# A change to a kernel

A Trainium2 kernel in raw Bass. Each change is traced through the code before it is run; then its result is given, and at the end why.

## The inputs

From the reference program:

~~~python
D_MODEL = 2048
BATCH = 1
SEQ = 256
DEPTH = 1
N_META = 16
GRID_W = 64
ROW_WIN = 8
COL_WIN = 16
NA_HEAD_DIM = 64
NA_WIDTH = D_MODEL // 2
NA_HEADS = NA_WIDTH // NA_HEAD_DIM
SSM_WIDTH = D_MODEL // 2
SSM_GROUP = 16
SSM_GROUPS = SSM_WIDTH // SSM_GROUP
SSM_STATE = 64
DT_MIN = 1e-3
DT_MAX = 1e-1
D_FF = ((8 * D_MODEL // 3 + 255) // 256) * 256
CONV_W = 3
RMS_EPS = 1e-6
IN_SPLITS = [NA_WIDTH, 2 * NA_WIDTH, 3 * NA_WIDTH, 3 * NA_WIDTH + SSM_WIDTH,
             3 * NA_WIDTH + SSM_WIDTH + D_MODEL]
IN_COLS = 3 * NA_WIDTH + SSM_WIDTH + 2 * D_MODEL
kernel_name = "hybrid_natten_s5_convffn_encoder"
_drawn_inputs = setup_inputs
def setup_inputs(seed: int = 0) -> dict:
    key = jax.random.key(seed)
    ks = jax.random.split(key, 24)
    f32 = jnp.float32
    G, N, C = SSM_GROUPS, SSM_STATE, SSM_GROUP
    def nrm(k, shape, scale):
        return jax.random.normal(k, shape, f32) * scale
    n_idx = jnp.arange(N, dtype=f32)
    lam_re = -0.5 + 0.01 * jax.random.normal(ks[5], (DEPTH, 2, G, N), f32)
    lam_im = math.pi * n_idx + 0.01 * jax.random.normal(ks[6], (DEPTH, 2, G, N), f32)
    log_step = jax.random.uniform(ks[7], (DEPTH, 2, G), f32, math.log(DT_MIN), math.log(DT_MAX))
    b_scale = (2.0 * C) ** -0.5
    c_scale = (2.0 * N) ** -0.5
    return {
        "x": nrm(ks[0], (BATCH, SEQ, D_MODEL), 1.0),
        "meta_tokens": nrm(ks[1], (N_META, D_MODEL), 1.0),
        "norm1_g": 1.0 + nrm(ks[2], (DEPTH, D_MODEL), 0.02),
        "w_in": nrm(ks[3], (DEPTH, D_MODEL, IN_COLS), D_MODEL ** -0.5),
        "na_rpb": nrm(ks[4], (DEPTH, NA_HEADS, 2 * ROW_WIN - 1, 2 * COL_WIN - 1), 0.02),
        "ssm_lam_re": lam_re,
        "ssm_lam_im": lam_im,
        "ssm_log_step": log_step,
        "ssm_b_re": nrm(ks[8], (DEPTH, 2, G, N, C), b_scale),
        "ssm_b_im": nrm(ks[9], (DEPTH, 2, G, N, C), b_scale),
        "ssm_c_re": nrm(ks[10], (DEPTH, 2, G, C, N), c_scale),
        "ssm_c_im": nrm(ks[11], (DEPTH, 2, G, C, N), c_scale),
        "ssm_d": nrm(ks[12], (DEPTH, SSM_WIDTH), 1.0),
        "w_glu": nrm(ks[13], (DEPTH, SSM_WIDTH, SSM_WIDTH), SSM_WIDTH ** -0.5),
        "w_proj_na": nrm(ks[14], (DEPTH, NA_WIDTH, D_MODEL), NA_WIDTH ** -0.5),
        "w_proj_ssm": nrm(ks[15], (DEPTH, SSM_WIDTH, D_MODEL), SSM_WIDTH ** -0.5),
        "w_out": nrm(ks[16], (DEPTH, D_MODEL, D_MODEL), D_MODEL ** -0.5),
        "norm2_g": 1.0 + nrm(ks[17], (DEPTH, D_MODEL), 0.02),
        "w_up": nrm(ks[18], (DEPTH, D_MODEL, 2 * D_FF), D_MODEL ** -0.5),
        "conv_w": nrm(ks[19], (DEPTH, CONV_W, D_FF), CONV_W ** -0.5),
        "conv_b": nrm(ks[20], (DEPTH, D_FF), 0.01),
        "w_down": nrm(ks[21], (DEPTH, D_FF, D_MODEL), D_FF ** -0.5),
        "final_g": 1.0 + nrm(ks[22], (D_MODEL,), 0.02),
    }
def setup_inputs(seed=0):
    import zlib
    import numpy as np
    out = dict(_drawn_inputs(seed))
    spreads = {}
    factors = {'norm1_g': 8.0,
     'na_rpb': 23.808,
     'ssm_lam_re': 64.0,
     'ssm_lam_im': 27.286,
     'ssm_log_step': 25.911,
     'ssm_b_re': 39.76,
     'ssm_b_im': 39.432,
     'ssm_c_re': 39.392,
     'ssm_c_im': 39.568,
     'norm2_g': 3.647,
     'conv_b': 23.946,
     'final_g': 7.971}
    for name, (base, spread) in spreads.items():
        noise = np.random.default_rng([zlib.crc32(name.encode()), seed]).standard_normal(out[name].shape)
        drawn = base * np.exp(spread * noise) if base else spread * noise
        out[name] = __import__('jax').numpy.asarray(drawn.astype(out[name].dtype))
    for name, factor in factors.items():
        out[name] = (out[name] * factor).astype(out[name].dtype)
    return out
~~~

## The kernel

This version passes the check below. Parts that the changes do not touch are left out, as marked.

~~~python
import math
from contextlib import ExitStack
import numpy as np
import concourse.bass as bass
from concourse import mybir
D_MODEL = 2048
SEQ = 256
N_META = 16
GRID_W = 64
ROW_WIN = 8
COL_WIN = 16
DH = 64
HEADS = (D_MODEL // 2) // DH
HALF = D_MODEL // 2
GROUP = 16
GROUPS = HALF // GROUP
STATE = 64
D_FF = ((8 * D_MODEL // 3 + 255) // 256) * 256
# ... lines 19 to 21 left out
DIRS = 2
P = 128
L = N_META + SEQ
LIVE = N_META - 2
NL = L - LIVE
KT = D_MODEL // P
KH = HALF // P
FT = D_FF // P
DEPTH = 4
UNIT = 1024
CB = 256
HB = 512
UKT = UNIT // CB
X_PARTS = ((0, 2), (2, 4), (4, 8), (8, 12), (12, 16))
# ... lines 36 to 38 left out
CHUNK = 4
NCH = L // CHUNK
PAIRS = GROUPS // 2
GSLOTS = 3
WSLOTS = 2
PB = P // (2 * GROUP)
TG = P // GROUP
# ... lines 46 to 53 left out
WK = N_META + GRID_ROWS * KCOLS
NB = WK - P
KB = P // 2
KA = WK - KB
KEYS_A = (slice(0, KA), slice(KB, WK))
TWO_PI_HI = 6.28125
TWO_PI_MID = 0.0019350051879882812
# ... lines 61 to 67 stand in the diff
    ACT = mybir.ActivationFunctionType
    ALU = mybir.AluOpType
    AX = mybir.AxisListType
    ds = bass.ds
    q_d = nc.dram_tensor("q_scratch", [KH, P, SEQ], F, kind="Internal").ap()
    k_d = nc.dram_tensor("k_scratch", [KH, P, 2 * WK], F, kind="Internal").ap()
# ... lines 74 to 79 stand in the diff
        def sem(name):
            return ctx.enter_context(nc.semaphore(name))
        base = (nc.sbuf_base + 31) // 32 * 32
        cursor = [base]
        def keep(name, shape, dt=F):
            t = nc.alloc_sbuf_tensor_at(name, shape, dt, offset=cursor[0])
            cursor[0] += (int(np.prod(shape[1:])) * 4 + 31) // 32 * 32
# ... lines 87 to 101 left out
        ident = keep("ident", [P, P])
# ... lines 103 to 109 left out
        sgm = keep("half_signs", [P, 2])
        eye = keep("same_channel", [P, 2, GROUP])
        arena = (cursor[0] + 31) // 32 * 32
        def at(name, off, shape, dt=F):
            assert off % 32 == 0 and arena + off + int(np.prod(shape[1:])) * 4 <= nc.sbuf_usable_end, (name, off)
            return nc.alloc_sbuf_tensor_at(name, shape, dt, offset=arena + off)
        X = at("scan_states", 0, [P, NCH // 2, DIRS * GROUPS, 2])
        prm = at("params", 0, [P, 24, P])
        pw = at("powers", 12288, [P, CHUNK + 1, 2, P])
# ... lines 119 to 128 left out
        U2 = at("u_chunks", o_y + 8704, [P, PAIRS, NCH])
        R1 = at("b_states", 52736, [P, DIRS * GROUPS, GROUP])
        C1 = at("c_states", 60928, [P, DIRS * GROUPS, GROUP])
        C2 = at("c_swapped", 69120, [P, DIRS * GROUPS, GROUP])
        pwG1 = at("pow_out", 77312, [P, DIRS * GROUPS, CHUNK])
        pwG2 = at("pow_out_im", 79360, [P, DIRS * GROUPS, CHUNK])
        aa = at("chunk_step", 81408, [P, 2, DIRS * GROUPS])
# ... lines 136 to 147 stand in the diff
        yl = at("y_loaded", o_y, [P, KH, CHUNK, NCH])
        yT = at("y_ssm", 87744, [P, KH, L])
        anh = at("attn_hi", 44032, [P, KH, NL], R)
        anl = at("attn_lo", 44032 + 8256, [P, KH, NL], R)
        strip = nc.alloc_sbuf_tensor_at("lag_strip", [P, 2, LAGS, GROUP], F, offset=o_sq)
        qm = nc.alloc_sbuf_tensor_at("q_meta", [P, KH, 2], F, offset=o_sq + 896)
        km = nc.alloc_sbuf_tensor_at("k_meta", [P, KH, N_META], F, offset=o_sq + 960)
# ... lines 155 to 160 left out
        S = at("scores", 80128, [P, 4, WK])
# ... lines 162 to 184 left out
        ps = ctx.enter_context(nc.psum_tensor("ps", [P, 8, 512], F))
# ... lines 186 to 191 left out
        s_tab = [sem(f"state_tables_loaded_{n}") for n in "bc"]
# ... lines 193 to 216 left out
        s_u = sem("u_chunks_ready")
        s_kev = sem("qkv_block_copied")
        s_kst = [sem(f"qk_stored_{i}") for i in range(2)]
        s_vtd = sem("v_block_copied")
        s_vtp = sem("v_transposed")
# ... lines 222 to 229 stand in the diff
        s_scan = sem("scan_done")
        s_gm = sem("g_made")
        s_kps = sem("strip_summed")
        s_st = sem("strip_masked")
        s_yps = sem("y_summed")
# ... lines 235 to 328 left out
        def bias_load(eng, b):
            if b > 1:
                eng.wait_ge(s_bm, b - 1)
            eng.dma_start(bi[:, b % 2, :, :], near_bias[b]).then_inc(s_bl[b % 2], 16)
        @block.sync
        def _(sp):
            def x_load(n):
                first, last = X_PARTS[n]
                sp.dma_start(x0T[:, first:last, :], tokens[:, first:last, :]).then_inc(s_x[n], 16)
            def load(base_u, k, src):
                if isinstance(base_u, int) and base_u + k < DEPTH:
                    pass
                else:
                    sp.wait_ge(s_lo, base_u + (k - DEPTH + 1))
# ... lines 343 to 345 left out
                sp.dma_start(dst, src).then_inc(s_raw[k % DEPTH], 16)
# ... lines 347 to 360 left out
            first_load(5)
            x_load(4)
            first_load(6)
            first_load(7)
            sp.dma_start(prm[:, 0:3, :], ssm_params).then_inc(s_par, 16)
# ... lines 366 to 372 stand in the diff
                else:
                    for h in range(2):
                        sp.dma_start(swapped[64 * h:64 * h + 64, gs, :], src[64 - 64 * h:128 - 64 * h, gs, :])\
                          .then_inc(s_tab[n], 16)
            for k in range(8):
                load_in(U_U, 3 * HALF, 1, (k,))
# ... lines 379 to 386 stand in the diff
                if k == 0:
                    sp.wait_ge(s_ust, 16 * 4)
# ... lines 389 to 396 stand in the diff
                if 8 <= u < 12:
                    table_load(1, u - 8)
            for i in range(ITERS_IN):
                load_in(U_Q, 0, i)
            def y_store(t):
                sp.wait_ge(s_yge, t + 1)
                sp.dma_start(y_d[t, :, :, :, :, :].rearrange("b g j c n -> (g j c) b n"),
                             U2[:, PB * t:PB * (t + 1), :]).then_inc(s_yst[t % 2], 16)
            def y_load(t):
                sp.wait_ge(s_yst[t % 2], 16 * (t // 2 + 1))
                for j in range(CHUNK):
                    sp.dma_start(yl[:, t, j, :], y_d[t, :, :, j, :, :].rearrange("b g c n -> (b g) c n")).then_inc(s_yl, 16)
            for i in range(4):
                load_in(U_G, 4 * HALF, i)
            for t in range(KH):
# ... lines 412 to 415 left out
                if t == 2:
                    for n in range(2):
                        sp.wait_ge(s_kst[n], 16 * 8)
                        sp.wait_ge(s_vst[n], 16 * 4)
                    sp.wait_ge(s_gm, KH // 2)
# ... lines 421 to 423 left out
                elif t == 5:
                    sp.wait_ge(s_gm, KH)
# ... lines 426 to 446 left out
            with sp.Fori(0, FT // 4) as i:
                for k in range(16):
                    col = i * (2 * CB) + ((k // 8) * CB + (k % 8 // 4) * D_FF)
                    load(U_UP + 16 * i, k, kblock(w_up[0], col, k % 4))
            for half in range(2):
                with sp.Fori(0, FT // 4) as i:
                    for k in range(4):
                        src = w_down[0][ds(i * (4 * P) + k * P, P), half * UNIT:(half + 1) * UNIT]
                        load((U_DOWN + FT * half) + 4 * i, k, src)
            for h in range(2):
                sp.wait_ge(s_oc[h], 1)
                sp.dma_start(out[0, 0:P, h * HALF:(h + 1) * HALF], otok[:, 0, h * HALF:(h + 1) * HALF]).then_inc(s_out, 16)
            for c in range(2):
                for h in range(2):
                    sp.wait_ge(s_oc[h], c + 2)
                    sp.dma_start(out[0, P:SEQ, cols_of(h, c)], otok[:, 1, cols_of(h, c)]).then_inc(s_out, 16)
            sp.wait_ge(s_out, 96)
        def hi_unit(act, base_u, k):
# ... lines 465 to 467 left out
            act.activation(slot(whi, k), slot(raw, k), ACT.Copy).then_inc(s_hi, 1)
        def lo_unit(pool, base_u, k):
            pool.wait_ge(s_hi, base_u + (k + 1))
            pool.tensor_tensor(slot(wlo, k), slot(raw, k), slot(whi, k).bitcast(F), ALU.subtract).then_inc(s_lo, 1)
# ... lines 472 to 476 left out
        def _(pool):
# ... lines 478 to 515 left out
            def bias_reach(b):
# ... lines 517 to 519 left out
                for ht in range(4):
                    last = pool.tensor_tensor(
# ... lines 522 to 541 left out
        def _(act):
# ... lines 543 to 554 left out
            def x_hi(n):
                act.wait_ge(s_x[n], 16)
                for k in range(*X_PARTS[n]):
                    act.activation(hnh[:, k, :], x0T[:, k, :], ACT.Copy, scale=gains[:, k:k + 1]).then_inc(s_nh, 1)
# ... lines 559 to 602 left out
            def v_copy(i, k):
# ... lines 604 to 610 left out
                act.activation(vm[:, 4 * i + 2 * k:4 * i + 2 * k + 2, :].rearrange("p a b -> p (a b)"),
                               ps[0:N_META, b, 0:CB], ACT.Copy, scale=tsp[0:N_META, 0:1]).then_inc(s_vcp, 1)
            def v_store(i, k):
                act.wait_ge(s_vcp, 2 * i + (k + 1 + SEED))
                col = i * (2 * CB) + k * CB
                act.dma_start(v_d[:, :, col:col + CB].rearrange("h p c -> p h c"), vst[k][0:KA, 0:2, :]).then_inc(s_vst[k], 16)
                act.dma_start(o_d[:, col:col + CB], vst[k][:, 2, :]).then_inc(s_vst[k], 16)
            def v_blocks(i):
                for k in range(2):
# ... lines 620 to 624 left out
                    for h in range(2):
                        last = act.activation(window(stg[:, k, :, :], h), window_source(2 * k, h), ACT.Copy)
                    last.then_inc(s_vtd, 1)
# ... lines 628 to 630 left out
                    elif i:
                        v_copy(i - 1, 1)
                        v_store(i - 1, 1)
            for i in range(ITERS_IN):
                v_blocks(i)
            v_copy(ITERS_IN - 1, 1)
            def store_block(n):
# ... lines 638 to 657 stand in the diff
            act.wait_ge(s_pd, 1)
            for t in range(KH):
# ... lines 660 to 667 stand in the diff
                    hi_unit(act, U_K + DEPTH, 2 * t + 3)
            def q_copy(n):
                act.wait_ge(s_used, U_Q + 4 * (n + 1))
                act.wait_ge(s_kst[n % 2], 32 * (n // 2 + 2))
                banks = 2 * ((n + 1) % 2)
# ... lines 673 to 675 left out
                act.activation(qm[:, 2 * n:2 * n + 2, :], ps[:, banks:banks + 2, 0:2], ACT.Copy).then_inc(s_qev, 1)
# ... lines 677 to 679 left out
            def gate_copy(n):
                act.wait_ge(s_used, U_G + 4 * (n + 1))
                banks = 2 * ((n + 1) % 2)
                act.activation(gate_na[:, 2 * n:2 * n + 2, :], ps[:, banks:banks + 2, 0:NL], ACT.Copy).then_inc(s_ga, 1)
# ... lines 684 to 694 left out
            for t in range(KH):
                hi_unit(act, U_G + 4 * G_SCAN + DEPTH, t)
                act.wait_ge(s_yps, t + 1)
                act.activation(U2[:, PB * t:PB * (t + 1), :], ps[:, 4:4 + PB, 0:NCH], ACT.Gelu_apprx_tanh).then_inc(s_yge, 1)
            def att_exp(b):
                act.wait_ge(s_nm, b + 1 + SEED)
                for ht in range(4):
                    last = act.activation(S[:, ht, :], S[:, ht, :], ACT.Exp,
                                          bias=stat[:, 0, ht:ht + 1], accum_out=stat[:, 1, ht:ht + 1])
                last.then_inc(s_e, 1)
            def att_hi(b):
                act.wait_ge(s_pv, b + 1 + SEED)
                for t in range(2):
                    last = act.activation(by_query(anh[:, b, 2:NL])[:, t, :, :],
                                          ps[:, t, 2 * WK:2 * WK + P].rearrange("p (r c) -> p r c", c=QCOLS), ACT.Copy)
                last.then_inc(s_ah, 1)
# ... lines 711 to 713 left out
            def y_order():
# ... lines 715 to 717 left out
                act.activation(ygh[:, :, :], yT[:, :, LIVE:L], ACT.Copy).then_inc(s_ygh, 1)
# ... lines 719 to 733 left out
            act.activation(ptm[:, :], ps[0:N_META, 2, 0:2 * HEADS], ACT.Copy).then_inc(s_m6, 1)
# ... lines 735 to 739 left out
            for q in range(2):
# ... lines 741 to 755 left out
                for m in range(4):
                    act.wait_ge(s_z, 4 * q + m + 1)
                    act.activation(zh[:, 4 * q + m, :], mt[:, m, :], ACT.Copy).then_inc(s_zh, 1)
# ... lines 759 to 849 left out
        def _(dve):
            for seeded in (s_nl, s_g, s_nm, s_al, s_mx, s_h1, s_fm, s_fl):
                dve.sem_inc(seeded, SEED)
            def lo(unit):
                lo_unit(dve, U_U, unit)
# ... lines 855 to 879 left out
            def gate_block(gate, f, two_banks):
                dve.tensor_tensor(gate[:, f:f + 2, :], two_banks,
                                  rstd[:, LIVE:L].unsqueeze(1).to_broadcast([P, 2, NL]), ALU.mult).then_inc(s_g, 1)
            def u_block(n):
                dve.wait_ge(s_used, U_U + max(4 * (n + 1), 7 + n))
                bank = U_BANKS[n]
                src = ps[:, bank:bank + 2, 0:L].rearrange("p k (c j) -> p k j c", j=CHUNK)
                by = rstd[:, :].rearrange("p (c j) -> p j c", j=CHUNK).unsqueeze(1).to_broadcast([P, 2, CHUNK, NCH])
                dve.tensor_tensor(un[:, 2 * n:2 * n + 2, :, :], src, by, ALU.mult).then_inc(s_u, 1)
            def k_block(n):
# ... lines 890 to 897 left out
                dve.tensor_tensor(km[:, 2 * n:2 * n + 2, :], ps[:, 0:2, 0:N_META],
                                  rstd[:, 0:N_META].unsqueeze(1).to_broadcast([P, 2, N_META]), ALU.mult).then_inc(s_kev, 1)
            def norm(which, n):
                dve.wait_ge(s_ss, which + 1)
                dve.tensor_scalar(rstd[:, 0:n], ps[:, 6, 0:n], 1.0 / D_MODEL, EPS, ALU.mult, ALU.add).then_inc(s_var, 1)
# ... lines 903 to 906 left out
            def mul(o, a, b):
                dve.tensor_tensor(o, a, b, ALU.mult)
# ... lines 909 to 940 left out
            dve.tensor_scalar(v(10), v(5), 1.0 / (2 * math.pi), ROUND, ALU.mult, ALU.add).then_inc(s_pcp, 1)
# ... lines 942 to 954 left out
            dve.tensor_scalar(qsc[0:2, 2:3], ps[0:2, 7, 6:7], SCALE, None, ALU.mult).then_inc(s_tsp, 1)
# ... lines 956 to 961 left out
            mul(a1[0], v(6), v(10))
            mul(a1[1], v(6), v(8))
            dve.drain()
            cmul(a2, a1, a1, tmp)
            lo(17)
            cmul((pw[:, 3, 0, :], pw[:, 3, 1, :]), a2, a1, tmp)
# ... lines 968 to 973 stand in the diff
            mul(v(17), v(1), v(1))
            dve.drain()
            dve.tensor_tensor(v(16), v(16), v(17), ALU.add)
            mul(v(18), v(15), v(0))
            mul(v(19), a1[1], v(1))
            mul(v(20), a1[1], v(0))
            mul(v(21), v(15), v(1))
# ... lines 981 to 997 left out
            lo(22)
            mul(parts[2], w_re, q_im)
            mul(parts[3], w_im, q_re)
            dve.drain()
            dve.tensor_tensor(gq[:, 1:CHUNK, 0, :], parts[0], parts[1], ALU.subtract)
            dve.tensor_tensor(gq[:, 1:CHUNK, 1, :], parts[2], parts[3], ALU.add)
            dve.drain()
# ... lines 1005 to 1014 stand in the diff
            dve.tensor_scalar(aa[:, 1, :], pw[:, CHUNK, 1, :], sgm[:, 1:2], None, ALU.mult)
            dve.drain()
            dve.memset(X[:, 0, :, 0], 0.0).then_inc(s_pd, 1)
            dve.wait_ge(s_const, 2)
            for b in range(PB):
                rs = slice(32 * b, 32 * b + 32)
                dve.tensor_copy(eye[rs, :, :].rearrange("p g c -> p (g c)"), ident[rs, rs])
            shape = [P, DIRS, TG, CHUNK, GROUP]
            def by_tile(table, t):
# ... lines 1024 to 1026 left out
            def matrices(dst, pa, ta, pb, tb, t, pick):
                o = dst.rearrange("p d e (j c) -> p d e j c", c=GROUP)
                u = t1[:, :, :, :].rearrange("p d e (j c) -> p d e j c", c=GROUP)
                for d in range(DIRS):
                    mul(o[:, d], by_tile(pa, t)[:, d].unsqueeze(3).to_broadcast(shape[:1] + shape[2:]),
                        pick(ta, t)[:, d].unsqueeze(2).to_broadcast(shape[:1] + shape[2:]))
                    mul(u[:, d], by_tile(pb, t)[:, d].unsqueeze(3).to_broadcast(shape[:1] + shape[2:]),
                        pick(tb, t)[:, d].unsqueeze(2).to_broadcast(shape[:1] + shape[2:]))
# ... lines 1035 to 1052 stand in the diff
            w_make(1)
            lo(34)
            lo(35)
            def s_copy(t):
                dve.wait_ge(s_sps, t + 1)
                src = ps[:, 6:8, 0:PB * NCH].rearrange("p g (b n m) -> p g b n m", b=PB, m=2)[:, :, :, ::-1, ::-1]
                for m in range(2):
                    last = dve.tensor_copy(arriving(1, t, m), src[:, :, :, 0:NCH // 2 - m, m])
                last.then_inc(s_ssb, 1)
            for t in range(KH):
# ... lines 1063 to 1072 left out
                elif t == KH - 2:
                    dve.wait_ge(s_tab[1], 96)
# ... lines 1075 to 1092 left out
            dve.nop().then_inc(s_scan, 1)
            def strip_out(t):
# ... lines 1095 to 1100 left out
                same = strip[:, :, CHUNK - 1, :]
                dve.scalar_tensor_tensor(out=same, in0=eye[:, :, :], scalar=dcol[:, t:t + 1], in1=same,
                                         op0=ALU.mult, op1=ALU.add).then_inc(s_st, 1)
# ... lines 1104 to 1133 left out
            def att_scores(b):
# ... lines 1135 to 1139 left out
                for t in range(2):
                    last = dve.scalar_tensor_tensor(out=S[:, t:4:2, :], in0=ps[:, 0:2, WK * t:WK * (t + 1)],
# ... lines 1142 to 1145 left out
            def att_norm(b):
# ... lines 1147 to 1149 left out
                for ht in range(4):
                    last = dve.tensor_scalar(S[:, ht, :], S[:, ht, :], stat[:, 1, ht:ht + 1], None, ALU.mult)
# ... lines 1152 to 1158 left out
            def att_lo(b):
                dve.wait_ge(s_ah, b + 1)
                for t in range(2):
                    last = dve.tensor_tensor(by_query(anl[:, b, 2:NL])[:, t, :, :],
# ... lines 1163 to 1240 left out
            for i in range(4):
                for k in range(2):
                    dve.wait_ge(s_used, 8 * i + (U_OUT + 4 * (k + 1)))
                    for m in range(2):
                        h = xT[:, ds(4 * i + (2 * k + m), 1), LIVE:L].rearrange("p k n -> p (k n)")
                        last = dve.tensor_tensor(h, h, ps[:, 2 * k + m, 0:NL], ALU.add)
# ... lines 1247 to 1305 left out
            for t in range(2):
                h2_add(t, 1, 0)
                h2_gain(t, 1, 0)
                if t:
                    dve.wait_ge(s_dn, 4)
                    for half in range(2):
                        dve.tensor_tensor(htok[:, 1, cols_of(1, 1)][:, half_of(half)], otok[:, 1, cols_of(1, 1)][:, half_of(half)],
                                          ps[:, 7, half_of(half)], ALU.add).then_inc(s_h2, 1)
# ... lines 1314 to 1329 left out
        def _(pe):
            for seeded in (s_pv, s_vtp):
                pe.sem_inc(seeded, SEED)
            mm = nc.tensor.matmul
            def half_unit(base_u, k, q, units, m, xh, xl, lo, n, bank, by_tile=False):
                if m == 0:
                    pe.wait_ge(s_lo, base_u + (k + 1))
                for t in range(UKT):
# ... lines 1338 to 1345 left out
                    ins = mm(o, slot(wlo, k)[:, cols], xh[:, kt, lo:lo + n], start=False, stop=kt == units * UKT - 1)
                if m == 1:
                    ins.then_inc(s_used, 1)
# ... lines 1349 to 1367 left out
            def scale_sum():
                pe.wait_ge(s_xss, 4)
                mm(ps[:, 6, 0:L], ones[:, :], sq[:, 0, :], start=True, stop=True).then_inc(s_ss, 1)
            def scale_transposes():
# ... lines 1372 to 1379 left out
                nc.tensor.transpose(ps[0:2, 7, 6:7], prq[0:1, SEQ:SEQ + 2], ident[0:1, 0:1]).then_inc(s_ptp, 1)
# ... lines 1381 to 1383 left out
            def v_transposes(i, k):
# ... lines 1385 to 1389 left out
                for m in range(2):
                    for t in range(2):
                        first = WK * t + KB * t
                        nc.tensor.transpose(ps[0:KA, b, t * CB + m * P:t * CB + (m + 1) * P],
                                            stg[:, k % 2, m, first:first + KA], ident[:, :])
                    ins = nc.tensor.transpose(ps[:, b + 1, m * P:(m + 1) * P], stg[:, k % 2, m, KA:KA + P], ident[:, :])
                ins.then_inc(s_vtp, 1)
            def v_blocks(i, start):
                for k in range(2):
                    if start and k:
                        pe.wait_ge(s_u, 4)
                    pe.wait_ge(s_vtd, 2 * i + (k - 1 + SEED))
# ... lines 1402 to 1424 stand in the diff
                for d in range(DIRS):
# ... lines 1426 to 1438 stand in the diff
            for t in range(KH):
                chunk_in(t)
                if t + 1 < KH:
# ... lines 1442 to 1450 stand in the diff
                elif n:
                    pe.wait_ge(s_qev, n - 1)
                product(U_Q, 4 * n, 4, hnh, hnl, LIVE, NL, (2 * ((n + 1) % 2), 2 * ((n + 1) % 2) + 1))
            for n in range(G_SCAN):
                if n < 2:
                    pe.wait_ge(s_qev, 3 + n)
                else:
# ... lines 1458 to 1463 stand in the diff
                for d in (1, 0):
                    for b in range(PB):
                        o = ps[32 * b:32 * b + 32, 2, 0:2 * LAGS * GROUP].rearrange("p (g s) -> p g s", g=2)
                        first = (CHUNK - 1) * GROUP * (1 - d)
                        ins = mm(o[:, :, first:first + CHUNK * GROUP],
                                 R1[:, GROUPS * d + TG * t + 2 * b:GROUPS * d + TG * t + 2 * b + 2, :].rearrange("p g c -> p (g c)"),
                                 Gn[:, t % GSLOTS, d, 2 * b:2 * b + 2, :], start=d == 1, stop=d == 0, skip_group_check=True)
                ins.then_inc(s_kps, 1)
            def chunk_out(t):
# ... lines 1473 to 1481 left out
                for j in range(CHUNK):
                    for b in range(PB):
                        rs = slice(32 * b, 32 * b + 32)
                        for g in range(2):
                            ins = mm(ps[64 * g:64 * g + 64, 4 + b, 0:NCH],
                                     strip[rs, g, CHUNK - 1 - j:2 * CHUNK - 1 - j, :].rearrange("p l c -> p (l c)"),
                                     un[rs, t, j, :], start=False, stop=j == CHUNK - 1, skip_group_check=True)
                ins.then_inc(s_yps, 1)
# ... lines 1490 to 1511 left out
            def meta_scores():
                pe.wait_ge(s_yge, KH)
                for h in range(HEADS):
                    b, hh = h // 2, h % 2
                    hs = slice(DH * hh, DH * (hh + 1))
                    ins = mm(ps[0:2, 4 + hh, b * N_META:(b + 1) * N_META], qm[hs, b, :], km[hs, b, :], start=True, stop=True)
                ins.then_inc(s_m1, 1)
            def scores(b):
# ... lines 1520 to 1523 left out
                for t in range(2):
                    for hh in range(2):
                        hs = slice(DH * hh, DH * (hh + 1))
                        ins = mm(ps[:, hh, WK * t:WK * (t + 1)], qs[hs, j, t * P:(t + 1) * P],
                                 ks[hs, j, WK * t:WK * (t + 1)], start=True, stop=True)
                ins.then_inc(s_qk, 1)
            def probs_t(b):
# ... lines 1531 to 1536 left out
                for hh in range(2):
                    first = 2 * WK * hh + KA
                    ins = nc.tensor.transpose(ps[:, 5, P * hh:P * (hh + 1)], joint[:, first:first + P], ident[:, :])
                ins.then_inc(s_ptps, 1)
            def values(b):
# ... lines 1542 to 1544 left out
                for part in range(2):
                    for t in range(2):
                        other = slice(KB * t, KB * (t + 1))
                        for hh in range(2):
                            hs = slice(DH * hh, DH * (hh + 1))
                            o = ps[hs, t, 2 * WK:2 * WK + P]
                            if part == 0:
                                col = slice(P * (2 * hh + t), P * (2 * hh + t + 1))
                                mm(o, va[0:KA, j, t, hs], PA[0:KA, col], start=True, stop=False, skip_group_check=True)
                            else:
                                ins = mm(o, vb[other, j, hs], PB2[other, P * hh:P * (hh + 1)], start=False, stop=True,
# ... lines 1556 to 1579 left out
            for h in range(HEADS):
                b, hh = h // 2, h % 2
                ins = nc.tensor.transpose(ps[0:N_META, 2, 2 * h:2 * h + 2], sm[:, hh, b, :], ident[0:2, 0:2])
# ... lines 1583 to 1586 left out
            for h in range(HEADS):
                b, hh = h // 2, h % 2
                hs = slice(DH * hh, DH * (hh + 1))
                ins = mm(ps[hs, 3, 2 * b:2 * b + 2], vm[:, b, hs], ptm[:, 2 * h:2 * h + 2], start=True, stop=True)
# ... lines 1591 to 1613 left out
            def norm_sum():
                pe.wait_ge(s_sqa, KT)
                mm(ps[:, 6, 0:NL], ones[:, :], sqj[:, 0:NL], start=True, stop=True).then_inc(s_ss, 1)
# ... lines 1617 to 1632 left out
            def h1_transposes(h):
                for t in range(2):
                    for c in range(2):
                        for k in range(4):
                            ins = nc.tensor.transpose(ps[:, 4 + 2 * t + c, k * P:(k + 1) * P],
                                                      xT[:, 8 * h + 4 * c + k, N_META + t * P:N_META + (t + 1) * P], ident[:, :])
                        ins.then_inc(s_ht, 1)
            pe.wait_ge(s_fm, FT - 2 + SEED)
            for kt in range(FT):
                pe.wait_ge(s_lo, U_DOWN + kt + 1)
                pe.wait_ge(s_fl, kt + 1 + SEED)
                for t in range(2):
                    for c in range(2):
                        ins = down(0, kt, t, c)
                ins.then_inc(s_used, 1)
# ... lines 1648 to 1654 left out
            for kt in range(FT - DEPTH):
                pe.wait_ge(s_lo, U_DOWN + FT + kt + 1)
                for t in range(2):
                    for c in range(2):
                        ins = down(1, kt, t, c)
                ins.then_inc(s_used, 1)
            for kt in range(FT - DEPTH, FT):
                pe.wait_ge(s_lo, U_DOWN + FT + kt + 1)
                for c in range(2):
                    ins = down(1, kt, 0, c)
                    if kt == FT - 1:
                        ins.then_inc(s_dn, 1)
            for c in range(2):
                for kt in range(FT - DEPTH, FT):
                    ins = down(1, kt, 1, c)
                ins.then_inc(s_dn, 1)
# ... lines 1671 to 1673 left out
def _near_bias(rpb):
# ... lines 1675 to 1682 left out
    return np.stack(by_half, axis=4).reshape(HEADS // 2, P, 4, GRID_ROWS * KCOLS)
def layouts(inputs):
    a = {name: np.asarray(inputs[name]) for name in inputs}
    tokens = np.concatenate([a["meta_tokens"], a["x"][0]], axis=0)
    lam_step = [a["ssm_lam_re"][0], a["ssm_lam_im"][0],
                np.broadcast_to(a["ssm_log_step"][0][:, :, None], (DIRS, GROUPS, STATE))]
    by_state = np.stack([v.transpose(2, 0, 1).reshape(STATE, DIRS * GROUPS) for v in lam_step], axis=1)
# ... lines 1690 to 1695 stand in the diff
        "ssm_params": np.concatenate([by_state, by_state], axis=0),
        "skip_cols": _by_partition(a["ssm_d"][0]),
# ... lines 1698 to 1703 stand in the diff
    for name in _WEIGHTS:
        out[name] = a[name]
    return {name: np.ascontiguousarray(v) for name, v in out.items()}
def kernel(**inputs):
    import numpy as _np
# ... lines 1709 to 1720 left out
~~~

## The check

Each version is built for the chip and then run in the instruction-level simulator with its race detector on. The run must end, and the outputs must be finite and agree with the reference within bounds. A version can fail by a data race, a semaphore race, a deadlock, NaN or inf, wrong values, a read of memory that it has not written, or a refusal by the build. The simulator fills memory that was never written with NaN and refuses most reads of bytes that still belong to an earlier tile.

## Change 1, to the kernel above

~~~diff
--- before.py
+++ after.py
@@ -61,7 +61,7 @@
 TWO_PI_LO = 2 * math.pi - TWO_PI_HI - TWO_PI_MID
 ROUND = 1.5 * 2 ** 23
 PI_BELOW = 3.1415925
-def encoder_block(nc, tokens, gain_cols, ssm_params, skip_cols, conv_cols, b_rows, c_rows, near_bias, w_in, w_glu,
+def encoder_block(nc, tokens, gain_cols, ssm_params, skip_cols, conv_cols, b_rows, b_cols, c_rows, near_bias, w_in, w_glu,
                   w_proj_na, w_proj_ssm, w_out, w_up, w_down, final_g, out):
     F = mybir.dt.float32
     R = mybir.dt.float32r
@@ -74,6 +74,7 @@
     v_d = nc.dram_tensor("v_scratch", [2, KA, HALF], F, kind="Internal").ap()
     o_d = nc.dram_tensor("v_other_scratch", [P, HALF], F, kind="Internal").ap()
     u_d = nc.dram_tensor("u_scratch", [KH, P, CHUNK, NCH], F, kind="Internal").ap()
+    p_d = nc.dram_tensor("power_scratch", [KH, DIRS, PB, 2 * CHUNK, P], F, kind="Internal").ap()
     y_d = nc.dram_tensor("y_scratch", [KH, PB, 2, CHUNK, GROUP, NCH], F, kind="Internal").ap()
     ctx = ExitStack()
     with ctx:
@@ -136,12 +137,11 @@
         dcol = at("d_columns", 82432, [P, KH])
         gmask = at("group_mask", 82560, [P, 2, LAGS, GROUP])
         t1 = at("t1", 83456, [P, DIRS, TG, CHUNK * GROUP])
-        R2 = at("b_swapped", 87552, [P, DIRS * GROUPS, GROUP])
-        pwW1 = at("pow_in", 95744, [P, DIRS * GROUPS, CHUNK])
-        pwW2 = at("pow_in_im", 97792, [P, DIRS * GROUPS, CHUNK])
         xsq = (tr, at("x_squares", o_y + 8704, [P, DEPTH, L]))
-        Wn = at("w_nat", 99840, [P, WSLOTS, DIRS, TG, CHUNK * GROUP])
-        WT = at("w_tr", 108032, [P, DIRS, PB, P])
+        BT = at("b_by_channel", 87552, [P, WSLOTS, DIRS, PB, 2, STATE])
+        PT = at("powers_by_channel", 95744, [P, WSLOTS, DIRS, PB, 2, STATE])
+        WT = at("w_in_states", 103936, [P, WSLOTS, DIRS, PB, 2, STATE])
+        pst = at("powers_by_group", 95744, [P, CHUNK, 2, STATE])
         stg = at("qkv_stage", 112128, [P, 2, 2, 2 * WK])
         Gn = at("g_nat", 87552, [P, GSLOTS, DIRS, TG, CHUNK * GROUP])
         gate_na = at("gate_na", 101888, [P, KT, NL])
@@ -222,8 +222,12 @@
         s_vcp = sem("v_copied")
         s_vst = [sem(f"v_stored_{i}") for i in range(2)]
         s_wm = sem("w_made")
-        s_wtp = sem("w_transposed")
-        s_wts = sem("w_copied")
+        s_pwk = sem("powers_known")
+        s_pwt = sem("powers_transposed")
+        s_pwc = sem("powers_copied")
+        s_pws = sem("powers_stored")
+        s_bt = [sem(f"b_by_channel_loaded_{n}") for n in range(WSLOTS)]
+        s_pt = [sem(f"powers_by_channel_loaded_{n}") for n in range(WSLOTS)]
         s_sps = sem("chunk_inputs_summed")
         s_ssa = sem("chunk_inputs_copied_fwd")
         s_ssb = sem("chunk_inputs_copied_bwd")
@@ -366,7 +370,7 @@
             sp.dma_start(dcol[:, :], skip_cols).then_inc(s_par, 16)
             sp.dma_start(cvw[:, :], conv_cols).then_inc(s_par, 16)
             def table_load(n, piece):
-                same, swapped, src = ((R1, R2, b_rows), (C1, C2, c_rows))[n]
+                same, swapped, src = ((R1, None, b_rows), (C1, C2, c_rows))[n]
                 gs = slice(GROUPS * (piece % 2), GROUPS * (piece % 2 + 1))
                 if piece < 2:
                     sp.dma_start(same[:, gs, :], src[:, gs, :]).then_inc(s_tab[n], 16)
@@ -379,8 +383,16 @@
                 if k == 4:
                     sp.wait_ge(s_nl, KT + SEED)
                     sp.wait_ge(s_xsq, 4)
-                if k >= 4:
+                if 4 <= k < 6:
                     table_load(0, k - 4)
+            def w_load(t):
+                n = t % WSLOTS
+                if t >= WSLOTS:
+                    sp.wait_ge(s_wm, t - WSLOTS + 1)
+                sp.dma_start(BT[:, n, :, :, :, :].rearrange("p d b r n -> p (d b r n)"), b_cols[t]).then_inc(s_bt[n], 16)
+                for q in range(2 * CHUNK):
+                    sp.dma_start(PT[GROUP * q:GROUP * (q + 1), n, :, :, :, :].rearrange("p d b r n -> p (d b) (r n)"),
+                                 p_d[t, :, :, q, :].rearrange("d b x -> (d b) x").unsqueeze(0).to_broadcast([GROUP, DIRS * PB, P])).then_inc(s_pt[n], 16)
             load_in(U_V, 2 * HALF, 0)
             for k in range(8):
                 load_in(U_V, 2 * HALF, 1, (k,))
@@ -389,8 +401,20 @@
                 g, j = k // CHUNK, k % CHUNK
                 sp.dma_start(U2[64 * g + GROUP * j:64 * g + GROUP * (j + 1), :, :],
                              u_d[:, :, j, :].rearrange("k (b g c) n -> g c (k b) n", b=PB, g=2)[g]).then_inc(s_u2, 16)
+            sp.wait_ge(s_pwc, 1)
+            for t in range(KH):
+                for d in range(DIRS):
+                    sp.dma_start(p_d[t, d, :, :, :].rearrange("b (g j) x -> (b g) (j x)", g=2),
+                                 pst[64 * d + TG * t:64 * d + TG * (t + 1), :, :, :].rearrange("p j r n -> p (j r n)"))\
+                      .then_inc(s_pws, 16)
             for u in range(16):
                 load_in(U_K, HALF, u // 8, (u % 8,))
+                if u == 0:
+                    sp.wait_ge(s_pws, 16 * DIRS * KH)
+                if u < 2:
+                    w_load(u)
+                elif u % 2 == 1 and u < 15:
+                    w_load((u + 1) // 2)
                 if u == 8:
                     for n in range(2):
                         sp.wait_ge(s_vst[n], 16 * 4)
@@ -638,20 +662,12 @@
                 act.wait_ge(s_kev, n + 1)
                 for m in range(2):
                     act.dma_start(k_d[2 * n + m, :, :], stg[:, n % 2, m, :]).then_inc(s_kst[n % 2], 16)
-            def wt_copy(t):
-                act.wait_ge(s_wtp, t + 1)
-                if t:
-                    act.wait_ge(s_sps, t)
-                for d in range(DIRS):
-                    last = act.activation(WT[:, d, :, :].rearrange("p b s -> p (b s)"), ps[:, 2 + d, :], ACT.Copy)
-                last.then_inc(s_wts, 1)
             def s_copy(t):
                 act.wait_ge(s_sps, t + 1)
                 src = ps[:, 4:6, 0:PB * NCH].rearrange("p g (b n m) -> p g b n m", b=PB, m=2)
                 for m in range(2):
                     last = act.activation(arriving(0, t, m), src[:, :, :, 0:NCH // 2 - m, m], ACT.Copy)
                 last.then_inc(s_ssa, 1)
-            wt_copy(0)
             v_store(ITERS_IN - 1, 1)
             hi_unit(act, U_K + DEPTH, 0)
             hi_unit(act, U_K + DEPTH, 1)
@@ -660,8 +676,6 @@
                 s_copy(t)
                 if 2 * t + 2 < 16:
                     hi_unit(act, U_K + DEPTH, 2 * t + 2)
-                if t + 1 < KH:
-                    wt_copy(t + 1)
                 if t % 2 == 1:
                     store_block(t // 2)
                 if 2 * t + 3 < 16:
@@ -968,6 +982,7 @@
             u_block(3)
             lo(18)
             cmul((pw[:, 4, 0, :], pw[:, 4, 1, :]), a2, a2, tmp)
+            dve.nop().then_inc(s_pwk, 1)
             lo(19)
             dve.tensor_scalar(v(15), a1[0], 1.0, None, ALU.subtract)
             mul(v(16), v(0), v(0))
@@ -1005,10 +1020,7 @@
             for d in range(DIRS):
                 lo(23 + d)
                 dq = slice(GROUPS * d, GROUPS * (d + 1))
-                kin = pw[:, 1:CHUNK + 1, :, dq] if d else pw[:, CHUNK:0:-1, :, dq]
                 kout = gq[:, CHUNK - 1::-1, :, dq] if d else gq[:, :, :, dq]
-                dve.tensor_copy(pwW1[:, dq, :], kin[:, :, 0, :].rearrange("p k q -> p q k"))
-                dve.tensor_scalar(pwW2[:, dq, :], kin[:, :, 1, :].rearrange("p k q -> p q k"), sgm[:, 0:1], None, ALU.mult)
                 dve.tensor_scalar(pwG1[:, dq, :], kout[:, :, 0, :].rearrange("p k q -> p q k"), sgm[:, 1:2], None, ALU.mult)
                 dve.tensor_scalar(pwG2[:, dq, :], kout[:, :, 1, :].rearrange("p k q -> p q k"), -1.0, None, ALU.mult)
             dve.tensor_copy(aa[:, 0, :], pw[:, CHUNK, 0, :])
@@ -1035,18 +1047,37 @@
                 dve.drain()
                 return dve.tensor_tensor(dst, dst, t1[:, :, :, :], ALU.add)
             def w_make(t):
+                n = t % WSLOTS
+                dve.wait_ge(s_bt[n], 16 * (t // WSLOTS + 1))
+                dve.wait_ge(s_pt[n], 16 * 2 * CHUNK * (t // WSLOTS + 1))
                 if t >= WSLOTS:
-                    dve.wait_ge(s_wtp, t - WSLOTS + 1)
-                matrices(Wn[:, t % WSLOTS, :, :, :], pwW1, R1, pwW2, R2, t, by_tile).then_inc(s_wm, 1)
+                    dve.wait_ge(s_sps, t - WSLOTS + 1)
+                flat = lambda table: table[:, n, :, :, :, :].rearrange("p d b r n -> p (d b) r n")
+                by_re, by_im = (flat(PT)[:, :, r:r + 1, :].to_broadcast([P, DIRS * PB, 2, STATE]) for r in range(2))
+                part = t1[:, :, :, :].rearrange("p d e (r n) -> p (d e r n)", n=STATE)\
+                    .rearrange("p (q r n) -> p q r n", r=2, n=STATE)
+                mul(flat(WT), by_re, flat(BT))
+                mul(part, by_im, flat(BT)[:, :, ::-1, :])
+                dve.drain()
+                dve.tensor_tensor(flat(WT)[:, :, 0, :], flat(WT)[:, :, 0, :], part[:, :, 0, :], ALU.subtract)
+                dve.tensor_tensor(flat(WT)[:, :, 1, :], flat(WT)[:, :, 1, :], part[:, :, 1, :], ALU.add).then_inc(s_wm, 1)
                 dve.drain()
             def g_make(t):
                 if t >= GSLOTS:
                     dve.wait_ge(s_yps, t - GSLOTS + 1)
                 matrices(Gn[:, t % GSLOTS, :, :, :], pwG1, C1, pwG2, C2, t, tile_of).then_inc(s_gm, 1)
                 dve.drain()
-            for n in range(25, 32):
+            lo(25)
+            lo(26)
+            dve.wait_ge(s_pwt, 1)
+            upper = [ps[:, 5 + 2 * h, CB:2 * CB].rearrange("p (k x) -> p k x", k=2) for h in range(2)]
+            by_j = pst[:, :, :, :].rearrange("p j r n -> p j (r n)")
+            for h in range(2):
+                dve.tensor_copy(by_j[64:128, 2 * h:2 * h + 2, :], upper[h][64:128])
+                last = dve.tensor_copy(by_j[0:64, 2 - 2 * h:4 - 2 * h, :], upper[h][0:64, ::-1, :])
+            last.then_inc(s_pwc, 1)
+            for n in range(27, 32):
                 lo(n)
-            dve.wait_ge(s_tab[0], 96)
             w_make(0)
             lo(32)
             lo(33)
@@ -1402,23 +1433,23 @@
                     product(U_V + 8 * i, 4 * k, 4, hnh, hnl, 0, L, (2 * k, 2 * k + 1))
                     if k or not start:
                         v_transposes(i, k - 1)
+            def power_transposes():
+                pe.wait_ge(s_pwk, 1)
+                for k in range(CHUNK):
+                    for r in range(2):
+                        col = CB + P * (k % 2) + STATE * r
+                        ins = nc.tensor.transpose(ps[:, 5 + 2 * (k // 2), col:col + STATE], pw[0:STATE, 1 + k, r, :],
+                                                  ident[0:STATE, 0:STATE])
+                ins.then_inc(s_pwt, 1)
             v_blocks(0, True)
+            power_transposes()
             with pe.Fori(1, ITERS_IN) as i:
                 v_blocks(i, False)
             def dense(u, xlo, n, banks):
                 for m in range(2):
                     half_unit(U_U, u, u % 4, 4, m, hnh, hnl, xlo, n, banks + m)
-            def w_trans(t):
+            def chunk_in(t):
                 pe.wait_ge(s_wm, t + 1)
-                if t:
-                    pe.wait_ge(s_wts, t)
-                for d in range(DIRS):
-                    for b in range(PB):
-                        ins = nc.tensor.transpose(ps[:, 2 + d, P * b:P * (b + 1)],
-                                                  Wn[:, t % WSLOTS, d, 2 * b:2 * b + 2, :].rearrange("p g s -> p (g s)"), ident[:, :])
-                ins.then_inc(s_wtp, 1)
-            def chunk_in(t):
-                pe.wait_ge(s_wts, t + 1)
                 if t:
                     pe.wait_ge(s_ssa, t)
                     pe.wait_ge(s_ssb, t)
@@ -1426,13 +1457,12 @@
                     for b in range(PB):
                         for g in range(2):
                             hs = slice(64 * g, 64 * g + 64)
-                            ins = mm(ps[:, 4 + 2 * d + g, NCH * b:NCH * (b + 1)], WT[hs, d, b, :], U2[hs, PB * t + b, :],
+                            ins = mm(ps[:, 4 + 2 * d + g, NCH * b:NCH * (b + 1)], WT[hs, t % WSLOTS, d, b, :, :].rearrange("p r n -> p (r n)"), U2[hs, PB * t + b, :],
                                      start=True, stop=True)
                 ins.then_inc(s_sps, 1)
             pe.wait_ge(s_vtd, 3 + SEED)
             dense(U_K, 0, L, 0)
             v_transposes(ITERS_IN - 1, 1)
-            w_trans(0)
             dense(U_K + 1, 0, L, 0)
             pe.wait_ge(s_vcp, 4 + SEED)
             pe.wait_ge(s_u2, 16 * 8)
@@ -1442,9 +1472,7 @@
                     if t % 2 == 1:
                         pe.wait_ge(s_kev, (t + 1) // 2)
                     dense(U_K + 2 * t + 2, 0, L, 0)
-                    w_trans(t + 1)
                     dense(U_K + 2 * t + 3, 0, L, 0)
-            pe.wait_ge(s_wts, KH)
             for n in range(4):
                 if n == 1:
                     pe.wait_ge(s_kev, 4)
@@ -1458,6 +1486,7 @@
                     pe.wait_ge(s_ga, n - 1)
                 product(U_G, 4 * n, 4, hnh, hnl, LIVE, NL, (2 * ((n + 1) % 2), 2 * ((n + 1) % 2) + 1))
             def kernels(t):
+                pe.wait_ge(s_tab[0], 32)
                 pe.wait_ge(s_gm, t + 1)
                 if t:
                     pe.wait_ge(s_st, t)
@@ -1690,6 +1719,9 @@
     b = [v[0].transpose(2, 0, 1, 3).reshape(STATE, DIRS * GROUPS, GROUP) for v in (a["ssm_b_re"], a["ssm_b_im"])]
     c = [v[0].transpose(3, 0, 1, 2).reshape(STATE, DIRS, KH, GROUPS // KH, GROUP).transpose(0, 2, 1, 3, 4)
          .reshape(STATE, DIRS * GROUPS, GROUP) for v in (a["ssm_c_re"], a["ssm_c_im"])]
+    b_cols = np.stack([a["ssm_b_re"][0], a["ssm_b_im"][0]]).reshape(2, DIRS, KH, PB, 2, STATE, GROUP)
+    b_cols = np.broadcast_to(b_cols.transpose(2, 4, 6, 1, 3, 0, 5)[:, :, None],
+                             (KH, 2, CHUNK, GROUP, DIRS, PB, 2, STATE))
     out = {
         "tokens": tokens.T.reshape(KT, P, L).transpose(1, 0, 2),
         "gain_cols": np.concatenate([_by_partition(a["norm1_g"][0]), _by_partition(a["norm2_g"][0])], axis=1),
@@ -1698,6 +1730,7 @@
         "conv_cols": np.concatenate([_by_partition(a["conv_w"][0, n]) for n in range(CONV_W)]
                                     + [_by_partition(a["conv_b"][0])], axis=1),
         "b_rows": np.concatenate(b, axis=0),
+        "b_cols": b_cols.reshape(KH, P, DIRS * PB * 2 * STATE),
         "c_rows": np.concatenate(c, axis=0),
         "near_bias": _near_bias(a["na_rpb"][0]),
     }
~~~

### Trace

1. Hunks in order.
- Signature: new input `b_cols`.
- New DRAM tensor `p_d` [8, 2, 4, 8, 128].
- SBUF: `R2`, `pwW1`, `pwW2`, `Wn` go; `BT` at 87552, `PT` at 95744, `WT` at 103936, each [P, 2, 2, 4, 2, 64]; `pst` at 95744.
- Semaphores: `s_wtp`, `s_wts` go; `s_pwk`, `s_pwt`, `s_pwc`, `s_pws`, `s_bt`, `s_pt` come.
- SP: `table_load(0, ·)` only for pieces 0 and 1; `w_load`; 16 stores of `pst` into `p_d`; `w_load` calls in the `u` loop.
- ACT: `wt_copy` and its calls go.
- DVE: `dve.nop().then_inc(s_pwk, 1)` after the fourth power; `pwW` writes go; new `w_make`; copies from banks 5 and 7 into `pst`; the wait on `s_tab[0]` goes.
- PE: `power_transposes` into banks 5 and 7, columns 256:512; `w_trans` goes; `chunk_in` reads `WT` by slot; `s_wts` wait goes; `kernels` waits `s_tab[0]` at 32.
- Host: `b_cols` layout.

2. Space. Each table holds 2·2·4·2·64 = 2048 floats = 8192 B. `BT` covers 87552–95744, `PT` 95744–103936, `WT` 103936–112128, and `stg` starts at 112128. The end equals the old one (108032 + 4096). `pst` is 512 floats = 2048 B at 95744–97792, inside `PT` slot 0.

3. Are the powers complete when PE reads them? `power_transposes` reads `pw[0:STATE, 1 + k, r, :]` for k = 0..3, so powers 1 to 4, after `pe.wait_ge(s_pwk, 1)`. The last writer is `cmul((pw[:, 4, 0, :], pw[:, 4, 1, :]), a2, a2, tmp)`, and the increment rides on `dve.nop()`. The Trainium skill, "PSUM — Partial Sum Buffer", states that a nop is a sequencer instruction, fires once earlier instructions are dispatched, and is no completion signal; only a drain waits for the engine to go idle. The body of `cmul` is left out. Printed callers chain `cmul(a2, a1, a1, tmp)`, `lo(17)`, `cmul(pw3, a2, a1, tmp)` with no drain between, and `a2` is read by the second; that reliance suggests a closing drain inside `cmul`, but the printed lines do not show it. The point stays open.

4. Bank 5, PE write against earlier readers. `v_transposes(i, k)` writes banks `b` and `b + 1`; the line setting `b` is left out. `product` in `v_blocks` uses banks 0 to 3, so the transposes sit in 4 to 7: `ps[0:KA, b, 0:512]` and `ps[:, b + 1, 0:256]`. The new transposes take columns 256:512 of banks 5 and 7, the halves left free if `b` is 4 or 6. With `ITERS_IN` = 2 (`s_vtd, 3 + SEED`, `s_vcp, 4 + SEED`), `v_blocks(0, True)` runs k = 0 without a transpose, then k = 1 with `v_transposes(0, 0)`, which fills one pair of banks and increments `s_vtp`. ACT's `v_copy(0, 0)` then reads that pair: bank `b` is printed (`ps[0:N_META, b, 0:CB]`), and `vst[k][:, 2, :]` stored to `o_d` can only come from bank `b + 1`, all 128 partitions.

5. PE's next instructions are `pe.wait_ge(s_pwk, 1)` and eight transposes, four into bank 5 and four into bank 7, all 128 partitions. The only wait is on `s_pwk`, a DVE signal raised after `lo(18)`. Units: U takes 16 (0–15), V follows from 16; `lo(18)` waits `s_hi` at 19, an ACT event early in the first V block, well before `v_copy(0, 0)`, which needs the products of units 16–19 and their copy. No wait on `s_vcp` that covers `v_copy(0, 0)` stands before `power_transposes`. So ACT's read of bank `b + 1`, columns 0:256, and PE's write of the same bank, columns 256:512, are unordered, whichever of 5 or 7 that bank is. The same page of the Trainium skill reports that a different address in the same bank and quadrant still collides, and rules to guard by bank, not by address. PE starts the power transposes right behind the `s_vtp` increment that releases ACT, so the two accesses also fall close in time. This is a bank conflict that nothing orders.

6. DVE's read of banks 5 and 7. `dve.wait_ge(s_pwt, 1)` orders the four `tensor_copy` calls after the power transposes. PE goes on into `v_blocks(1, False)`: `v_transposes(1, -1)` at k = 0 and `v_transposes(1, 0)` at k = 1 write both bank pairs. Nothing on PE waits for `s_pwc`. The DVE copies sit between `lo(26)` and `lo(27)`. `v_transposes(1, -1)` follows the product of units 24–27, which needs `s_lo` at 28, raised by `lo(27)` after the copies; DVE's queue is strict FIFO, so PE's later writes come after them. ACT is another matter: `v_copy(0, 0)` reads its bank pair around this time, and `lo(26)` only proves `s_hi` at 27. Whether that hi step follows `v_copy(0, 0)` on ACT lies in omitted lines; a second possible conflict, ACT read against DVE read.

7. `pst` contents. Transposes give partition = 64·d + group, columns (k%2, r, state). For h = 0, partitions 64:128 get j = 0, 1 from powers 1, 2; partitions 0:64 get j = 2, 3 from powers 2, 1. For h = 1: j = 2, 3 from powers 3, 4, and j = 0, 1 from powers 4, 3. This matches the removed `kin` (1..4 for d = 1, 4..1 for d = 0). All four j are written on all partitions.

8. `pst` against `PT`. Sixteen stores raise `s_pws` to 256, and `sp.wait_ge(s_pws, 16 * DIRS * KH)` at u = 0 precedes `w_load(0)`, which overwrites those bytes. The full count closes the alias.

9. `w_load` schedule: u = 0, 1 give t = 0, 1; u = 3, 5, …, 13 give t = 2..7. At t = 2 SP waits `s_wm` at 1, at t = 7 at 6, so the slot's reader is finished. `s_bt[n]` reaches 16, 32, 48, 64 and `s_pt[n]` 128, 256, 384, 512, the values `w_make` waits for; a slot's next loads issue only after that `w_make`. `w_make(0)` comes after `lo(31)` and needs `load_in` at u = 0 before it; the u = 0 slot wait needs `s_lo` at 29, reached earlier. No cycle appears there.

10. `w_make` arithmetic: `part` views `t1` as 8·2·64 = 1024 floats, its size. Real part p_re·b_re − p_im·b_im, imaginary p_re·b_im + p_im·b_re. `WT` slot reuse waits `s_sps` at t − 1, and `chunk_in` waits `s_wm` at t + 1. `b_cols` partitions run (g, j, c), as `U2` does.

11. Removed waits. `s_tab[0]` now totals 32 from two loads, waited in `kernels`. The old 96 exceeds the 64 of the printed level: pieces 2 and 3 issued two DMAs each, 6·16 = 96, consistent. With `w_trans` gone, banks 2, 3 have no reader left for the dropped `s_wts` wait to guard.

12. Weighing. Values, counts and space hold. The fault met first is the unordered pair of step 5, PE writing bank 5 or 7 while ACT's `v_copy(0, 0)` reads it, absent any ordering on every schedule. The nop of step 3 and the DVE reads of step 6 are possible faults of the same kind. The forecast is a data race.

Verdict before the run: it fails with a data race (chance of passing: 22 in 100).

### Result

The version failed with a data race.

~~~text
PsumBankConflict: PSUM bank conflict (core 0): Activation READ(ps) and the earlier PE WRITE(ps) both use PSUM bank 5, partitions 0-31, and nothing orders them: the earlier instruction is PE instruction #607 and engine Activation is only synchronized with PE instructions through #603.
Prior Instruction I-5443 :  PE Matmult out=[dt.float32@ps_set+3008:[[4096, 128], [1, 64]]] in=[dt.float32@ident_59_set:[[128, 64], [1, 64]], dt.float32@powers_70_set+640:[[1280, 64], [1, 128]]] start_tensor_calc=True stop_tensor_calc=True is_transpose=True tile_size=(64, 128) tile_position=(0, 0) 
Current Instruction I-1682 : ACT Activation out=[dt.float32@v_stage_a_73_set+512:[[768, 128], [1, 256]]] in=[dt.float32@ps_set+2560:[[4096, 128], [1, 256]], 0, dt.float32@token_scale_by_partition_65_set+2:[[8, 128], [1, 1]], 0] func=ActivationFunctionType.Copy 
~~~

## Trying a fix

Step 5 found this fault. The message settles its bank: Activation's `v_copy(0, 0)` reads bank 5, columns 0:256, synchronized through PE #603, while PE #607 writes columns 448:512. `power_transposes` needs a wait for the copy's `s_vcp` increment, which brings the count to 1 + SEED.

~~~diff
--- before.py
+++ after.py
@@ -1436,4 +1436,5 @@
             def power_transposes():
                 pe.wait_ge(s_pwk, 1)
+                pe.wait_ge(s_vcp, 1 + SEED)
                 for k in range(CHUNK):
                     for r in range(2):
~~~

The first V copy now precedes both banks' power transposes, and through `s_pwt` also DVE's reads, closing step 6's conflict. The copy was synchronized only through #603, before the new wait, so it likely needs nothing behind that wait and no cycle forms. Later copies need later PE transposes, so the count is not overrun. The nop after `cmul`, whose body is left out, and faults in the new tables and their DMAs remain the risk. Chance of passing: 79 in 100.

The patched version passed the check.

The pass confirms that `pe.wait_ge(s_vcp, 1 + SEED)` removes the reported conflict; the patched version was not run on a chip. It cures the fault, because PE now starts the power transposes after the V copy. The message prints Activation's read of bank 5 into the first V stage; that it belongs to `v_copy(0, 0)` is inferred, since that part of the function is left out. Because the run ended, that copy and what stands ahead of it need nothing from PE behind the new wait. The patch gives up the overlap of that copy with the power transposes, bank 7's included, and with PE's work behind them.

## Why change 1 failed

The rule is in the message and in the Trainium skill, "PSUM — Partial Sum Buffer": two engines on one bank and quadrant collide even at disjoint columns. Before the change PE wrote nothing into the bank between the first V transposes and the next block's, so no PE write stood beside this copy.

On a chip, an overlap in time raises `PSUM_COLLISION` and the reader mostly gets wrong data, by the same page (not run).

The trace in hindsight. Step 5 decided it, and it holds: it named the pair and the rule. Step 4 inferred the read of bank `b + 1` from left-out lines, and the message bears it out. Step 5's unit numbers and step 6's ordering of later PE writes through `lo(27)` rest on a left-out `U_V`; the patched version keeps that ordering as it was and passes. Step 6's ACT-against-DVE doubt about the first V copy is closed in the patched version, where DVE's reads follow the copy through PE and `s_pwt`. Step 3's `dve.nop().then_inc(s_pwk, 1)` stands in the patched version: the checker accepts it, likely through a drain in the left-out `cmul`, which settles nothing about the chip.

To carry over. When a change places new PE output in the unused columns of a PSUM bank, list every other engine that touches that bank and quadrant in the same stretch and find the semaphore that orders each access, since disjoint columns do not separate them.
